# A change to a kernel

A Trainium2 kernel in Tile for eight cores. Each change is traced through the code before it is run; then its result is given, and at the end why.

## The inputs

From the reference program:

~~~python
D_MODEL = 2048
BATCH = 1
SEQ = 256
DEPTH = 2
DIFF_HEADS = 8
DIFF_HD = 64
DIFF_VD = 2 * DIFF_HD
DIFF_W = DIFF_HEADS * DIFF_VD
Q_BLOCK = 128
ROPE_THETA = 10000.0
LRU_W = 512
LRU_BLOCKS = 8
LRU_BD = LRU_W // LRU_BLOCKS
CONV_W = 4
LRU_C = 8.0
GLA_HEADS = 4
GLA_DK = 64
GLA_DV = 128
GLA_KW = GLA_HEADS * GLA_DK
GLA_VW = GLA_HEADS * GLA_DV
GLA_RANK = 16
GLA_NORMALIZER = 16.0
GLA_CHUNK = 64
D_MIX = DIFF_W + LRU_W + GLA_VW
IN_SIZES = (DIFF_HEADS * 2 * DIFF_HD, DIFF_HEADS * 2 * DIFF_HD, DIFF_W,
            LRU_W, LRU_W,
            GLA_KW, GLA_KW, GLA_VW, GLA_VW, GLA_RANK)
N_IN = sum(IN_SIZES)
D_FF = -(-8 * D_MODEL // (3 * 256)) * 256
NORM_EPS = 1e-6
kernel_name = 'hybrid_diffattn_rglru_gla_parallel_heads'
_first_inputs = setup_float32
_narrow_inputs = setup_float32
~~~

The reference program's inputs, by name, type and shape, before any split over the cores:

~~~text
x: bfloat16 [1, 256, 2048]
pre_mix_norm: bfloat16 [2, 2048]
post_mix_norm: bfloat16 [2, 2048]
pre_ffn_norm: bfloat16 [2, 2048]
post_ffn_norm: bfloat16 [2, 2048]
w_in: bfloat16 [2, 2048, 5648]
w_out: bfloat16 [2, 2048, 2048]
lambda_q1: bfloat16 [2, 64]
lambda_k1: bfloat16 [2, 64]
lambda_q2: bfloat16 [2, 64]
lambda_k2: bfloat16 [2, 64]
diff_subln: bfloat16 [2, 128]
conv_w: bfloat16 [2, 4, 512]
conv_b: bfloat16 [2, 512]
w_rgate: bfloat16 [2, 8, 64, 64]
b_rgate: bfloat16 [2, 512]
w_igate: bfloat16 [2, 8, 64, 64]
b_igate: bfloat16 [2, 512]
lru_lambda: bfloat16 [2, 512]
w_gla_gate_up: bfloat16 [2, 16, 256]
b_gla_gate: bfloat16 [2, 256]
gla_norm: bfloat16 [2, 128]
w_ffn_gate: bfloat16 [2, 2048, 5632]
w_ffn_up: bfloat16 [2, 2048, 5632]
w_ffn_down: bfloat16 [2, 5632, 2048]
~~~

## The kernel

This version passes the check below. Parts that the changes do not touch are left out, as marked.

~~~python
import contextlib
import math
import ml_dtypes
import numpy as np
import concourse.bass as bass
from concourse import mybir
BF = mybir.dt.bfloat16
F32 = mybir.dt.float32
ACTF = mybir.ActivationFunctionType
ALU = mybir.AluOpType
AX = mybir.AxisListType
RG = [list(range(8))]
CORES = ("core_a", "core_b", "hbm")
EPS = 1e-6
_E = mybir.EngineType
MANUAL = {_E.PE, _E.Activation, _E.DVE, _E.Pool}
def input_shard_spec():
    return {
        "w_ffn_gate": (None, None, CORES),
        "w_ffn_up": (None, None, CORES),
        "w_ffn_down": (None, CORES, None),
        "conv_w": (None, None, CORES),
        "conv_b": (None, CORES),
        "b_rgate": (None, CORES),
        "b_igate": (None, CORES),
        "lru_lambda": (None, CORES),
        "w_rgate": (None, CORES, None, None),
        "w_igate": (None, CORES, None, None),
        "w_gla_gate_up": (None, None, ("core_a", "core_b")),
        "b_gla_gate": (None, ("core_a", "core_b")),
        "gla_norm": (None, "hbm"),
    }
def _tables():
    p = np.arange(128)
    pos = np.arange(256, dtype=np.float32)
    i = (p % 64) % 32
    inv = (10000.0 ** (-(2.0 * i).astype(np.float32) / 64.0)).astype(np.float32)
    ang = pos[None, :] * inv[:, None]
    cos, sin = np.cos(ang), np.sin(ang)
    cs = np.stack([cos * 0.125, cos, sin * 0.125, sin], axis=1)
    ident = np.eye(128)
    rot = np.zeros((128, 128))
    for b in (0, 64):
        for m in range(32):
            rot[b + m + 32, b + m] = -1.0
            rot[b + m, b + m + 32] = 1.0
    q = np.arange(128)
    cmask = np.where(q[None, :] <= q[:, None], 0.0, -1e30)
    gmask = ((q[:, None] // 64 == q[None, :] // 64) & (q[:, None] <= q[None, :])).astype(float)
    onesd = np.full((128, 128), 1.0 / 2048)
    onesv = np.full((128, 128), 1.0 / 128)
    bfc = np.stack([ident, rot, cmask, gmask, onesd, onesv], axis=1)
    reset = np.ones((128, 128))
    reset[:, 0] = 0.0
    reset[:, 64] = 0.0
    sgn = np.ones((128, 1))
    f32c = np.concatenate([cs.reshape(128, 1024), reset], axis=1)
    return bfc.astype(ml_dtypes.bfloat16), f32c.astype(np.float32)
def kernel(tc, ins, outs):
    nc = tc.nc
    out = outs[0]
    V, S, T, G = nc.vector, nc.scalar, nc.tensor, nc.gpsimd
    es = contextlib.ExitStack()
    with es:
        es.enter_context(nc.allow_low_precision("bf16 activations"))
        es.enter_context(nc.allow_non_contiguous_dma("weight slices"))
        cp = es.enter_context(tc.sbuf_pool(name="consts", bufs=1))
# ... lines 68 to 71 left out
        def sbt(shape, dt, tag, h=0):
            return ap_.tile(shape, dt, name=f"{tag}{h}", tag=f"{tag}{h}")
        def acc(h):
            return pp.tile([128, 512], F32, name=f"acc{h}", tag=f"acc{h}", bufs=2)
        def small(kind, h):
            return pp.tile([128, 512], F32, name=f"{kind}{h}", tag=f"{kind}{h}", bufs=1)
        xt = [sbt([128, 2048], BF, "send", h) for h in range(2)]
        for h in range(2):
            nc.sync.dma_start(out=xt[h][:], in_=ins["x"][0, 128 * h : 128 * h + 128, :])
        bfa, f32a = _tables()
        bft = nc.inline_tensor(bfa, name="bf_tables")
        f32t = nc.inline_tensor(f32a, name="f32_tables")
        bfc = cp.tile([128, 6, 128], BF, name="bfc")
        nc.scalar.dma_start(out=bfc[:], in_=bft[:])
        ident, rot, cmask, gmask, onesd, onesv = [bfc[:, i, :] for i in range(6)]
        norms = ("pre_mix_norm", "post_mix_norm", "pre_ffn_norm", "post_ffn_norm")
        v1 = [cp.tile([32, 128], BF, name=f"v1_{i}") for i in range(4)]
        nc.scalar.dma_start(out=v1[0][:], in_=ins[norms[0]].rearrange("l (a b) -> (l a) b", b=128))
        S.preload_act_table_set("natural_log_exp_and_others")
        pid = nc.sync.partition_id()
        MT = ("q", "k", "xl", "g", "v", "gv", "gx")
        wi = {m: wp.tile([128, 16, 128], BF, name=f"wi_{m}") for m in MT}
        wo = [wp.tile([128, 2, 2048], BF, name=f"wo{l}") for l in range(2)]
        wgu = [wp.tile([128, 4, 1408], BF, name=f"wgu{k}") for k in range(4)]
        wd = [wp.tile([128, 2048], BF, name=f"wd{f}") for f in range(6)]
        V.memset(wi["xl"][:, :, 80:128], 0.0)
        V.memset(wd[5][64:128, :], 0.0)
        hd = pid // 2
        par = pid % 2
        W_SRC = {
            "q": ((0, pid * 128, 128),),
# ... lines 103 to 105 left out
            "v": ((0, pid * 128 + 2048, 128),),
            "gv": ((0, pid * 64 + 4608, 64), (64, hd * 128 - par * 64 + 4672, 64)),
            "gx": ((0, pid * 64 + 5120, 64), (64, pid * 64 + 3072, 64)),
        }
        def load_win(l, m, parts=1):
            src = ins["w_in"][l].rearrange("(k p) c -> p k c", p=128)
            for dst, off, n in W_SRC[m]:
                cols = slice(5632, 5648) if off is None else bass.ds(off, n)
                np_ = parts if n == 128 else 1
                for i in range(np_):
                    ks = slice(i * 16 // np_, (i + 1) * 16 // np_)
                    nc.sync.dma_start(out=wi[m][:, ks, dst : dst + n], in_=src[:, ks, cols])
        def load_wout(l):
            nc.sync.dma_start(out=wo[l][:, 0, :], in_=ins["w_out"][l, bass.ds(pid * 128, 128), :])
            nc.sync.dma_start(out=wo[l][0:64, 1, :], in_=ins["w_out"][l, bass.ds(pid * 64 + 1536, 64), :])
            nc.sync.dma_start(out=wo[l][64:128, 1, :], in_=ins["w_out"][l, bass.ds(pid * 64 + 1024, 64), :])
        def load_gu(l, k4):
            ks = slice(4 * k4, 4 * k4 + 4)
            gs, us = [ins[n][l].rearrange("(k p) c -> p k c", p=128) for n in ("w_ffn_gate", "w_ffn_up")]
            for i in range(2):
                k2 = slice(2 * i, 2 * i + 2)
                kk = slice(4 * k4 + 2 * i, 4 * k4 + 2 * i + 2)
                nc.sync.dma_start(out=wgu[k4][:, k2, 0:704], in_=gs[:, kk, :])
                nc.sync.dma_start(out=wgu[k4][:, k2, 768:1408], in_=us[:, kk, 0:640])
            nc.sync.dma_start(out=wgu[k4][:, :, 704:768], in_=us[:, ks, 640:704])
        def load_wd(l, f):
            n = 128 if f < 5 else 64
            for c in range(2):
                cs_ = slice(1024 * c, 1024 * c + 1024)
                nc.sync.dma_start(out=wd[f][0:n, cs_], in_=ins["w_ffn_down"][l, 128 * f : 128 * f + n, cs_])
        load_win(0, "q")
        sel = cp.tile([128, 16], BF, name="sel")
        nc.sync.dma_start(out=sel[:], in_=bft[:, 0, bass.ds(pid * 16, 16)])
        load_win(0, "k")
        load_win(0, "xl")
        f32c = cp.tile([128, 1152], F32, name="f32c")
        nc.sync.dma_start(out=f32c[:], in_=f32t[:])
        cs = f32c[:, 0:1024].rearrange("p (f t) -> p f t", f=4)
        reset = f32c[:, 1024:1152]
        load_win(0, "g")
        v2 = cp.tile([32, 128], BF, name="v2")
        G.memset(v2[:], 0.0)
        nc.sync.dma_start(out=v2[2:10, 0:64], in_=ins["conv_w"].rearrange("l j c -> (l j) c"))
        for i, n in ((3, "lru_lambda"), (4, "gla_norm")):
            nc.sync.dma_start(out=v2[10 + 2 * i : 12 + 2 * i, 0:64], in_=ins[n][:, :])
        nc.sync.dma_start(out=v2[0:2, :], in_=ins["diff_subln"][:, :])
        wgate, wgb, wgup, cd, cst = [], [], [], [], []
        for l in range(2):
            wg = cp.tile([128, 128], BF, name=f"wgate{l}")
            G.memset(wg[:], 0.0)
            for c, (w, b) in enumerate((("w_rgate", "b_rgate"), ("w_igate", "b_igate"))):
                nc.sync.dma_start(out=wg[0:64, 64 * c : 64 * c + 64], in_=ins[w][l, 0])
                nc.sync.dma_start(out=wg[64:65, 64 * c : 64 * c + 64], in_=ins[b][l : l + 1, :])
            wgate.append(wg)
            wu = cp.tile([128, 128], BF, name=f"wgb{l}")
            G.memset(wu[:], 0.0)
            for c in (0, 64):
                nc.sync.dma_start(out=wu[64:80, c : c + 64], in_=ins["w_gla_gate_up"][l])
                nc.sync.dma_start(out=wu[96:97, c : c + 64], in_=ins["b_gla_gate"][l : l + 1, :])
            wgb.append(wu)
            ct = cp.tile([128, 65], BF, name=f"cst{l}")
            V.memset(ct[96:97, 64:65], 1.0)
            nc.sync.dma_start(out=ct[96:97, 0:64], in_=ins["conv_b"][l : l + 1, :])
            cst.append(ct)
        lamv = cp.tile([1, 4, 2, 64], BF, name="lamv")
        for i, n in enumerate(("lambda_q1", "lambda_k1", "lambda_q2", "lambda_k2")):
            nc.sync.dma_start(out=lamv[0:1, i, :, :], in_=ins[n].rearrange("(o l) c -> o l c", o=1))
        for m in ("v", "gv", "gx"):
            load_win(0, m)
        for i in range(1, 4):
            nc.sync.dma_start(out=v1[i][:], in_=ins[norms[i]].rearrange("l (a b) -> (l a) b", b=128))
        load_wout(0)
        for k4 in range(4):
            load_gu(0, k4)
        for f in range(6):
            load_wd(0, f)
        def const1(val, name, p=128):
            t = cp.tile([p, 1], F32, name=name)
            V.memset(t[:], val)
            return t
        epst = const1(EPS, "epst")
        one = const1(1.0, "one")
        tiny = const1(-1.2e-7, "tiny")
        onef = cp.tile([1, 128], F32, name="onef")
# ... lines 190 to 192 left out
        xl = [cp.tile([128, 259], F32, name=f"xl{l}") for l in range(2)]
        hl = [cp.tile([64, 256], F32, name=f"hl{l}") for l in range(2)]
        sst = [cp.tile([64, 128], F32, name=f"sst{l}") for l in range(2)]
        kTt = [cp.tile([128, 256], BF, name=f"kT{l}") for l in range(2)]
        vt = [[cp.tile([128, 256], BF, name=f"v{l}{h}") for h in range(2)] for l in range(2)]
        qz = [cp.tile([128, 2, 128], BF, name=f"qz{h}") for h in range(2)]
        qe = [cp.tile([128, 128], BF, name=f"qe{h}") for h in range(2)]
        ke = [cp.tile([128, 128], BF, name=f"ke{h}") for h in range(2)]
        kdz = [cp.tile([128, 2, 128], BF, name=f"kdz{h}") for h in range(2)]
        sbf = [cp.tile([128, 128], BF, name=f"sbf{h}") for h in range(2)]
        hid = [cp.tile([128, 6, 128], BF, name=f"hid{h}") for h in range(2)]
        for l in range(2):
            cd.append(cp.tile([128, 4, 128], F32, name=f"cd{l}"))
            wgup.append(cp.tile([128, 128], F32, name=f"wgup{l}"))
        for l in range(2):
            G.memset(xl[l][:], 0.0)
            G.memset(xl[l][96:97, :], 1.0)
        for h in range(2):
            G.memset(qz[h][:], 0.0)
        G.memset(cd[0][:], 0.0)
        for h in range(2):
            for t in (qe, ke, kdz, sbf):
                G.memset(t[h][64:128], 0.0)
            G.memset(kdz[h][0:64], 0.0)
        G.memset(cd[1][:], 0.0)
        for h in range(2):
            G.memset(hid[h][64:128, 5, :], 0.0)
        wv = [cp.tile([128, 2, 16], F32, name=f"wv{i}") for i in range(4)]
        def vec_t(i, ps):
            T.matmul(ps, v1[i][:], ident[0:32, 0:32], start=True, stop=True)
            V.tensor_copy(wv[i][:].rearrange("p a b -> p (a b)"), ps)
        hT = [wo[1][:, h, :].rearrange("p (k t) -> p k t", k=16) for h in range(2)]
        xT = cp.tile([128, 2, 16, 16], F32, name="xT")
        vc = cp.tile([128, 22], F32, name="vc")
        lam8 = cp.tile([64, 2], F32, name="lam8")
        lam16 = cp.tile([64, 2], F32, name="lam16")
        nlam = cp.tile([128, 2], F32, name="nlam")
        subw = cp.tile([128, 2], F32, name="subw")
        hrecv = [xp.tile([128, 8, 256], BF, name=f"hrecv{h}") for h in range(2)]
        arecv = [xp.tile([128, 8, 256], BF, name=f"arecv{h}") for h in range(2)]
# ... lines 233 to 235 left out
        es.enter_context(tc.manual_schedule(engines=MANUAL))
        def xchg(dst, src, **kw):
            s = cc.sems[next(sem_i)]
            inc = cc.remote_dma_broadcast_einops(dst, src, remote_sem=s, **kw)
            cc.wait_inc(s, inc, acquire=[dst])
        def ag(dst, src):
            xchg(dst, src, repeat="R P F -> S P R F")
        def a2a(dst, src):
            xchg(dst, src, rearrange="R P S F -> S P R F")
        F = {}
        R = [0]
        def done(*key):
            F[key] = R[0]
        def need(*keys, delay=0):
            while any(k not in F or F[k] + delay > R[0] for k in keys):
                yield False
        def run(light, heavy):
            stall = 0
            while light or heavy:
# ... lines 255 to 270 left out
                assert stall < 200, [n for n, _ in light + heavy]
        def bct(ap, n=16):
            return ap.unsqueeze(2).to_broadcast([128, ap.shape[1], n])
        def bcd(ap):
            return ap.unsqueeze(1).to_broadcast([128, 16, 16])
        def first_norm(h):
            x = xt[h]
            ms = sbt([128, 2], F32, "fms", h)
            S.activation(wo[1][:, h, 0:1024], x[:, 0:1024], ACTF.Square, accum_out=ms[:, 0:1])
            V.tensor_tensor_reduce(wo[1][:, h, 1024:2048], x[:, 1024:2048], x[:, 1024:2048], 1.0, 0.0, ALU.mult, ALU.add, ms[:, 1:2])
            if h == 0:
                vec_t(0, small("at", 0)[:, 0:32])
            yield True
            rs = sbt([128, 2], F32, "frs", h)
            V.tensor_tensor(rs[:, 0:1], ms[:, 0:1], ms[:, 1:2], ALU.add)
            yield True
            S.activation(rs[:, 0:1], rs[:, 0:1], ACTF.Ln, bias=epst[:], scale=1.0 / 2048)
            yield True
            S.activation(rs[:, 0:1], rs[:, 0:1], ACTF.Exp, scale=-0.5)
            yield True
            dg = sbt([128, 2, 128], BF, "fdg", h)
            rh = sbt([128, 1], BF, "frh", h)
            V.tensor_copy(rh[:], rs[:, 0:1])
            V.tensor_tensor(rs[:, 1:2], rs[:, 0:1], rh[:], ALU.subtract)
            for i in range(2):
                V.tensor_scalar(dg[:, i, :], ident, rs[:, i : i + 1], None, ALU.mult)
            yield True
            for q in range(4):
                ps = acc(q % 2)[:].rearrange("p (k t) -> p k t", k=4)
                for i in range(4):
                    for j in range(2):
                        k = 4 * q + i
                        T.matmul(ps[:, i, :], x[:, 128 * k : 128 * k + 128], dg[:, j, :], start=i == 0 and j == 0, stop=j == 1, skip_group_check=True)
                if q % 2 == 0:
                    V.tensor_tensor(hT[h][:, 4 * q : 4 * q + 4, :], ps, bct(wv[0][:, 0, 4 * q : 4 * q + 4], 128), ALU.mult)
                else:
                    for i in range(4):
                        k = 4 * q + i
                        S.activation(hT[h][:, k, :], ps[:, i, :], ACTF.Copy, scale=wv[0][:, 0, k : k + 1])
                yield True
            done("h", 0, h)
        def setup_params():
            ps = small("g", 1)
            T.matmul(ps[:, 0:22], v2[0:22, :], ident[0:22, 0:22], start=True, stop=True)
            V.tensor_copy(vc[:], ps[:, 0:22])
            yield True
            for l in range(2):
                for j in range(4):
                    V.tensor_scalar(cd[l][0:64, j, 0:64], ident[0:64, 0:64], vc[0:64, 2 + 4 * l + j : 3 + 4 * l + j], None, ALU.mult)
                V.tensor_copy(cd[l][96:97, 3, 0:65], cst[l][96:97, :])
                G.tensor_copy(wgup[l][:], wgb[l][:])
                yield True
            lt = cp.tile([64, 2], F32, name="lt")
            S.activation(lt[:], vc[0:64, 16:18], ACTF.Abs)
            S.activation(lt[:], lt[:], ACTF.Exp, scale=-1.0)
            S.activation(lt[:], lt[:], ACTF.Ln, bias=one[0:64, :])
            V.scalar_tensor_tensor(lam8[:], vc[0:64, 16:18], 0.0, lt[:], ALU.min, ALU.subtract)
            V.tensor_scalar(lam8[:], lam8[:], 8.0, None, ALU.mult)
            V.tensor_scalar(lam16[:], lam8[:], 2.0, None, ALU.mult)
            yield True
            lp = cp.tile([1, 2, 2, 64], F32, name="lp")
            V.tensor_tensor(lp[:], lamv[:, 0::2, :, :], lamv[:, 1::2, :, :], ALU.mult)
            ls = cp.tile([1, 2, 2], F32, name="ls")
            V.reduce_sum(ls[:], lp[:], axis=AX.X)
            S.activation(ls[:], ls[:], ACTF.Exp)
            nl = cp.tile([1, 2], F32, name="nl")
            V.tensor_tensor(nl[:], ls[:, 1, :], ls[:, 0, :], ALU.subtract)
            for l in range(2):
                li = 0.8 - 0.6 * math.exp(-0.3 * l)
                V.tensor_scalar(nl[:, l : l + 1], nl[:, l : l + 1], -li, None, ALU.add)
            nlps = small("g", 0)
            T.matmul(nlps[:, 0:2], onef[:], nl[:], start=True, stop=True)
            V.tensor_copy(nlam[:], nlps[:, 0:2])
            for l in range(2):
                li = 0.8 - 0.6 * math.exp(-0.3 * l)
                V.tensor_scalar(subw[:, l : l + 1], vc[:, l : l + 1], 1.0 - li, None, ALU.mult)
            done("params")
        def setup_residual():
            yield from need(("h", 0, 1))
            ps = small("g", 1)
            for i in range(1, 4):
                vec_t(i, ps[:, 32 * i : 32 * i + 32])
            yield True
            ps = small("g", 0)
            for h in range(2):
                for d in range(16):
                    c = 256 * h + 16 * d
                    T.matmul(ps[:, c : c + 16], xt[h][:, 128 * d : 128 * d + 128], sel[:], start=True, stop=True, skip_group_check=True)
            V.tensor_copy(xT[:].rearrange("p h d t -> p (h d t)"), ps[:])
            done("residual")
            yield True
        def hk(l, h, k):
            return hrecv[h][:].rearrange("p r (d t) -> p r d t", d=16)[:, :, k, :]
        pj = {}
        def proj_alloc(l, h):
            a1 = acc(h)
            a0 = acc(h)
            pj[l, h] = (a0, a1)
        REG = {"q": (0, 0), "k": (0, 1), "g": (0, 2), "xl": (1, 0), "v": (1, 1), "gv": (1, 2), "gx": (1, 3)}
        FIRST = ("q", "xl")
        def proj_m(l, h, m):
            b, i = REG[m]
            o = pj[l, h][b][:, 128 * i : 128 * i + 128]
            for k in range(16):
                mv = hT[h][:, k, :] if l == 0 else hk(l, h, k)
                T.matmul(o, wi[m][:, k, :], mv, start=k == 0 and m in FIRST, stop=k == 15, skip_group_check=True)
                if k == 7:
                    yield True
            done("pj", l, h, m)
            yield True
        def proj0():
            yield from need(("h", 0, 0))
            for h in range(2):
                proj_alloc(0, h)
            for m in MT:
                for h in range(2):
                    yield from need(("h", 0, h))
                    yield from proj_m(0, h, m)
                yield False
                yield False
        def proj(l, h):
            yield from need(("h", l, h), delay=6)
            proj_alloc(l, h)
            for m in MT:
                yield from proj_m(l, h, m)
        yT, gsT, epT, oth = {}, {}, {}, {}
# ... lines 397 to 408 left out
        def get_y(l, h):
            if (l, h) not in yT:
                yT[l, h] = sbt([128, 2, 128], BF, "yT", h)
            return yT[l, h]
        def attn(l, h):
            hs = slice(128 * h, 128 * h + 128)
            yield from need(("pj", l, h, "q"), ("pj", l, h, "k"))
            a0 = pj[l, h][0][:].rearrange("p (m t) -> p m t", m=4)
            qkb = sbt([128, 2, 128], BF, "qkb", h)
            S.copy(qkb[:], a0[:, 0:2, :])
            t1 = sbt([128, 2, 128], F32, "t1", h)
            V.tensor_tensor(t1[:], a0[:, 0:2, :], cs[:, 0:2, hs], ALU.mult)
            yield True
            at = small("at", h)
            rps = at[:, 0:256].rearrange("p (m t) -> p m t", m=2)
            T.matmul(rps, rot, qkb[:], start=True, stop=True)
            yield True
            t2 = sbt([128, 2, 128], F32, "t2", h)
# ... lines 427 to 469 left out
            V.scalar_tensor_tensor(get_y(l, h)[:, 0, :], o, subw[:, l : l + 1], r[:], ALU.mult, ALU.mult)
            done("y0", l, h)
            yield True
        def values(l, h):
            yield from need(("pj", l, h, "v"))
            a1 = pj[l, h][1]
            vTb = sbt([128, 2, 128], BF, "vTb", h)
            S.copy(vTb[:, 0, :], a1[:, 128:256])
            yield from need(("pj", l, h, "gv"))
            S.copy(vTb[:, 1, :], a1[:, 256:384])
            yield True
            yield from need(("ot", l, h))
            ps = oth[l, h][:, 256:512]
            for i in range(2):
                T.matmul(ps[:, 128 * i : 128 * i + 128], vTb[:, i, :], ident, start=True, stop=True, skip_group_check=True)
            yield True
            V.tensor_copy(vt[l][h][:], ps)
            done("vv", l, h)
            yield True
        def gates(l, h):
            yield from need(("pj", l, h, "gx"))
            a1 = pj[l, h][1]
            gg = sbt([128, 128], F32, "gg", h)
            S.copy(gg[:], a1[:, 384:512])
            oth[l, h] = acc(h)
            done("ot", l, h)
            yield True
            c2 = 2.0 * math.sqrt(2.0 / math.pi)
            ar = sbt([128, 128], F32, "ar", h)
# ... lines 499 to 518 left out
            yield True
        def xl_evac(l, h):
            yield from need(("pj", l, h, "xl"))
            S.copy(xl[l][0:80, 3 + 128 * h : 131 + 128 * h], pj[l, h][1][0:80, 0:128])
            done("xl", l, h)
            yield True
        def gla(l, h):
            yield from need(("xl", l, h))
            if l == 0:
                yield from need(("params",))
            sl = slice(3 + 128 * h, 131 + 128 * h)
            g = small("g", h)
            z = g[:, 0:128]
            T.matmul(z, wgup[l][:], xl[l][:, sl], start=True, stop=True)
# ... lines 533 to 545 left out
            yield True
            ep = sbt([128, 128], F32, "ep", h)
            S.activation(ep[:], bc[:], ACTF.Exp, scale=sgn16[:])
            yield True
            yield from need(("pj", l, h, "g"))
            a0 = pj[l, h][0]
            V.scalar_tensor_tensor(qe[h][0:64, :], a0[0:64, 256:384], 0.125, ep[0:64, :], ALU.mult, ALU.mult)
            V.tensor_tensor(ke[h][0:64, :], a0[64:128, 256:384], ep[64:128, :], ALU.mult)
            yield True
            tps, kps = g[:, 128:256], g[:, 0:64]
            T.matmul(tps, ke[h][:], qe[h][:], start=True, stop=True, skip_group_check=True)
            T.matmul(kps, ke[h][:], ident[:, 0:64], start=True, stop=True, skip_group_check=True)
            yield True
# ... lines 559 to 610 left out
            V.scalar_tensor_tensor(get_y(l, h)[0:64, 1, :], gp[0:64, :], vc[0:64, 18 + l : 19 + l], r[:], ALU.mult, ALU.mult)
            done("y1", l, h)
            yield True
        def lru(l, h):
            yield from need(("xl", l, h), ("ot", l, h))
            if l == 0:
                yield from need(("params",))
            ot = oth[l, h]
            xc, gt = ot[:, 0:128], ot[:, 128:256]
            for j in range(4):
                b0 = 128 * h + j
                T.matmul(xc, cd[l][:, j, :], xl[l][:, b0 : b0 + 128], start=j == 0, stop=j == 3, skip_group_check=True)
            yield True
            xcb = sbt([128, 128], BF, "xcb", h)
            S.copy(xcb[:], xc)
            yield True
            T.matmul(gt, wgate[l][:], xcb[:], start=True, stop=True, skip_group_check=True)
            yield True
            sg = sbt([128, 128], F32, "sg", h)
            V.tensor_scalar(sg[:], gt, -44.0, None, ALU.max)
            yield True
            S.activation(sg[:], sg[:], ACTF.Exp, scale=-1.0)
            yield True
            S.activation(sg[:], sg[:], ACTF.Ln, bias=one[:])
            yield True
            S.activation(sg[:], sg[:], ACTF.Exp, scale=-1.0)
            yield True
            em = sbt([64, 128], F32, "em", h)
            S.activation(em[:], sg[0:64, :], ACTF.Exp, scale=lam16[:, l : l + 1], bias=tiny[0:64, :])
            u = sbt([64, 128], F32, "u", h)
            V.tensor_tensor(u[:], xc[0:64, :], sg[64:128, :], ALU.mult)
            yield True
            S.activation(em[:], em[:], ACTF.Ln, scale=-1.0, bias=one[0:64, :])
            yield True
            S.activation(em[:], em[:], ACTF.Exp, scale=0.5)
            yield True
            aa = sbt([64, 128], F32, "aa", h)
            S.activation(aa[:], sg[0:64, :], ACTF.Exp, scale=lam8[:, l : l + 1])
            V.tensor_tensor(u[:], u[:], em[:], ALU.mult)
            yield True
            hs = slice(128 * h, 128 * h + 128)
            if h == 1:
                yield from need(("hl", l))
            init = 0.0 if h == 0 else hl[l][:, 127:128]
            V.tensor_tensor_scan(hl[l][:, hs], aa[:], u[:], init, ALU.mult, ALU.add)
            if h == 0:
                done("hl", l)
            yield True
            yield from need(("gs", l, h))
            V.tensor_tensor(get_y(l, h)[64:128, 1, :], hl[l][:, hs], gsT[l, h][64:128, :], ALU.mult)
            done("y2", l, h)
            yield True
        ecnt = [0]
        def evac(dst, src):
            ecnt[0] += 1
            if ecnt[0] % 2:
                V.tensor_copy(dst, src)
            else:
                S.copy(dst, src)
        def evac_part(sd, a, d4):
            evac(
                sd[:, :, 4 * d4 : 4 * d4 + 4, :].rearrange("p s d t -> p d s t"),
                a[:].rearrange("p (d s t) -> p d s t", d=4, s=8),
            )
# ... lines 675 to 688 left out
        def ffn(l, h):
# ... lines 690 to 692 left out
            def bank():
                banks[0] += 1
                return acc((banks[0] + 1) % 2)
# ... lines 696 to 764 left out
            evac_part(sd, a, 3)
            a2a(arecv[h][:], sd[:].rearrange("p s d t -> p s (d t)"))
            done("down", l, h)
        def stat_rstd(src, ps, h):
            sq = sbt([128, 16, 16], BF, "sq", h)
            S.activation(sq[:], src, ACTF.Square)
            yield True
            T.matmul(ps, onesd, sq[:].rearrange("p d t -> p (d t)"), start=True, stop=True, skip_group_check=True)
            yield True
            ms = sbt([128, 16], F32, "ms", h)
            V.reduce_sum(ms[:], ps.rearrange("p (d t) -> p t d", d=16), axis=AX.X)
            yield True
            rs = sbt([128, 16], F32, "rs", h)
            S.activation(rs[:], ms[:], ACTF.Ln, bias=epst[:])
            yield True
            S.activation(rs[:], rs[:], ACTF.Exp, scale=-0.5)
            yield True
            return rs
        def boundary(l, h, kind):
# ... lines 784 to 790 left out
            yield True
            p3 = ps.rearrange("p (d t) -> p d t", d=16)
            t = sbt([128, 16, 16], F32, "resid", h)
            V.tensor_tensor(t[:], p3, bct(wv[1 + 2 * kind][:, l, :]), ALU.mult)
            rs = yield from stat_rstd(p3, g[:, 256:512], h)
            V.tensor_tensor(t[:], t[:], bcd(rs[:]), ALU.mult)
            yield True
            last = kind == 1 and l == 1
# ... lines 799 to 819 left out
        def finish_out(h):
# ... lines 821 to 823 left out
            for q in range(4):
# ... lines 825 to 832 left out
                yield True
        def reload():
            yield from need(("pj", 0, 1, "gx"))
            for m in MT:
                load_win(1, m, 2)
            load_wout(1)
            yield True
            yield from need(("gu", 0, 1))
            for k4 in range(4):
                load_gu(1, k4)
            yield True
            yield from need(("down", 0, 1))
            for f in range(6):
                load_wd(1, f)
            yield True
        light, heavy = [], []
        light += [("norm0", first_norm(0)), ("norm1", first_norm(1)), ("setup", setup_params()), ("setup", setup_residual()), ("reload", reload())]
        heavy += [("proj0", proj0())]
        for l in range(2):
            for h in range(2):
# ... lines 853 to 865 left out
~~~

## The check

Each version is built for the chip and then run in the instruction-level simulator with its race detector on. The run must end, and the outputs must be finite and agree with the reference within bounds. A version can fail by a data race, a semaphore race, a deadlock, NaN or inf, wrong values, a read of memory that it has not written, or a refusal by the build. The simulator fills memory that was never written with NaN and refuses most reads of bytes that still belong to an earlier tile. Tile gives a tile its slot at its first write; tiles of one tag take their slots in the order in which the code first writes them, while other ready work may be reordered; a deadlock over slots is found when the kernel is built. The race detector takes semaphore waits and drains, with what follows from them, as order. Queue order serves between TensorE's matmuls and transposes, except in the row-tile case below; on another engine it does not order a compute instruction's write after an earlier compute instruction's read, whatever the distance. It also counts as data races, when nothing orders them, two engines on one PSUM bank and 32-partition quadrant, reads included; two matmuls from different row tiles of one tiling mode into one bank and quadrant; and two Pool instructions in which different Q7 cores both read or both write the same 16 partitions, the cores being counted from each operand's start partition. A wait on an engine's compute instruction covers its earlier compute instructions. Most reads of SBUF or PSUM bytes last written under another tensor's name are refused, padding included.

## Change 1, to the kernel above

~~~diff
--- before.py
+++ after.py
@@ -13,6 +13,8 @@
 CORES = ("core_a", "core_b", "hbm")
 EPS = 1e-6
 _E = mybir.EngineType
+SYNC = mybir.DependencyInfo(mybir.DependencyClass.Sync, mybir.DependencyReason.DATA)
+IN_FLIGHT = 3
 MANUAL = {_E.PE, _E.Activation, _E.DVE, _E.Pool}
 def input_shard_spec():
     return {
@@ -37,7 +39,7 @@
     inv = (10000.0 ** (-(2.0 * i).astype(np.float32) / 64.0)).astype(np.float32)
     ang = pos[None, :] * inv[:, None]
     cos, sin = np.cos(ang), np.sin(ang)
-    cs = np.stack([cos * 0.125, cos, sin * 0.125, sin], axis=1)
+    tab = np.concatenate([cos[:32], sin[:32]], axis=1)
     ident = np.eye(128)
     rot = np.zeros((128, 128))
     for b in (0, 64):
@@ -47,15 +49,8 @@
     q = np.arange(128)
     cmask = np.where(q[None, :] <= q[:, None], 0.0, -1e30)
     gmask = ((q[:, None] // 64 == q[None, :] // 64) & (q[:, None] <= q[None, :])).astype(float)
-    onesd = np.full((128, 128), 1.0 / 2048)
-    onesv = np.full((128, 128), 1.0 / 128)
-    bfc = np.stack([ident, rot, cmask, gmask, onesd, onesv], axis=1)
-    reset = np.ones((128, 128))
-    reset[:, 0] = 0.0
-    reset[:, 64] = 0.0
-    sgn = np.ones((128, 1))
-    f32c = np.concatenate([cs.reshape(128, 1024), reset], axis=1)
-    return bfc.astype(ml_dtypes.bfloat16), f32c.astype(np.float32)
+    bfc = np.stack([ident, rot, cmask, gmask], axis=1)
+    return bfc.astype(ml_dtypes.bfloat16), tab.astype(np.float32)
 def kernel(tc, ins, outs):
     nc = tc.nc
     out = outs[0]
@@ -76,17 +71,18 @@
         def small(kind, h):
             return pp.tile([128, 512], F32, name=f"{kind}{h}", tag=f"{kind}{h}", bufs=1)
         xt = [sbt([128, 2048], BF, "send", h) for h in range(2)]
-        for h in range(2):
-            nc.sync.dma_start(out=xt[h][:], in_=ins["x"][0, 128 * h : 128 * h + 128, :])
+        nc.sync.dma_start(out=xt[0][:], in_=ins["x"][0, 0:128, :])
         bfa, f32a = _tables()
         bft = nc.inline_tensor(bfa, name="bf_tables")
         f32t = nc.inline_tensor(f32a, name="f32_tables")
-        bfc = cp.tile([128, 6, 128], BF, name="bfc")
+        bfc = cp.tile([128, 4, 128], BF, name="bfc")
         nc.scalar.dma_start(out=bfc[:], in_=bft[:])
-        ident, rot, cmask, gmask, onesd, onesv = [bfc[:, i, :] for i in range(6)]
+        ident, rot, cmask, gmask = [bfc[:, i, :] for i in range(4)]
+        cst32 = sbt([128, 2, 256], F32, "p", 1)[:].rearrange("p a b -> p (a b)")[0:32, :]
         norms = ("pre_mix_norm", "post_mix_norm", "pre_ffn_norm", "post_ffn_norm")
         v1 = [cp.tile([32, 128], BF, name=f"v1_{i}") for i in range(4)]
         nc.scalar.dma_start(out=v1[0][:], in_=ins[norms[0]].rearrange("l (a b) -> (l a) b", b=128))
+        nc.scalar.dma_start(out=cst32, in_=f32t[:])
         S.preload_act_table_set("natural_log_exp_and_others")
         pid = nc.sync.partition_id()
         MT = ("q", "k", "xl", "g", "v", "gv", "gx")
@@ -95,7 +91,10 @@
         wgu = [wp.tile([128, 4, 1408], BF, name=f"wgu{k}") for k in range(4)]
         wd = [wp.tile([128, 2048], BF, name=f"wd{f}") for f in range(6)]
         V.memset(wi["xl"][:, :, 80:128], 0.0)
-        V.memset(wd[5][64:128, :], 0.0)
+        onesd = cp.tile([128, 128], BF, name="onesd")
+        V.memset(onesd[:], 1.0 / 2048)
+        onesv = cp.tile([128, 128], BF, name="onesv")
+        V.memset(onesv[:], 1.0 / 128)
         hd = pid // 2
         par = pid % 2
         W_SRC = {
@@ -107,6 +106,12 @@
             "gv": ((0, pid * 64 + 4608, 64), (64, hd * 128 - par * 64 + 4672, 64)),
             "gx": ((0, pid * 64 + 5120, 64), (64, pid * 64 + 3072, 64)),
         }
+        loads = []
+        def wdma(dst, src):
+            i = nc.sync.dma_start(out=dst, in_=src)
+            if len(loads) >= IN_FLIGHT:
+                tc.add_manual_dep(i.ins, loads[-IN_FLIGHT].ins.name, SYNC, reason="paced loads")
+            loads.append(i)
         def load_win(l, m, parts=1):
             src = ins["w_in"][l].rearrange("(k p) c -> p k c", p=128)
             for dst, off, n in W_SRC[m]:
@@ -114,71 +119,63 @@
                 np_ = parts if n == 128 else 1
                 for i in range(np_):
                     ks = slice(i * 16 // np_, (i + 1) * 16 // np_)
-                    nc.sync.dma_start(out=wi[m][:, ks, dst : dst + n], in_=src[:, ks, cols])
+                    (nc.sync.dma_start if l == 0 else wdma)(wi[m][:, ks, dst : dst + n], src[:, ks, cols])
         def load_wout(l):
-            nc.sync.dma_start(out=wo[l][:, 0, :], in_=ins["w_out"][l, bass.ds(pid * 128, 128), :])
-            nc.sync.dma_start(out=wo[l][0:64, 1, :], in_=ins["w_out"][l, bass.ds(pid * 64 + 1536, 64), :])
-            nc.sync.dma_start(out=wo[l][64:128, 1, :], in_=ins["w_out"][l, bass.ds(pid * 64 + 1024, 64), :])
+            wdma(wo[l][:, 0, :], ins["w_out"][l, bass.ds(pid * 128, 128), :])
+            wdma(wo[l][0:64, 1, :], ins["w_out"][l, bass.ds(pid * 64 + 1536, 64), :])
+            wdma(wo[l][64:128, 1, :], ins["w_out"][l, bass.ds(pid * 64 + 1024, 64), :])
         def load_gu(l, k4):
             ks = slice(4 * k4, 4 * k4 + 4)
             gs, us = [ins[n][l].rearrange("(k p) c -> p k c", p=128) for n in ("w_ffn_gate", "w_ffn_up")]
             for i in range(2):
                 k2 = slice(2 * i, 2 * i + 2)
                 kk = slice(4 * k4 + 2 * i, 4 * k4 + 2 * i + 2)
-                nc.sync.dma_start(out=wgu[k4][:, k2, 0:704], in_=gs[:, kk, :])
-                nc.sync.dma_start(out=wgu[k4][:, k2, 768:1408], in_=us[:, kk, 0:640])
-            nc.sync.dma_start(out=wgu[k4][:, :, 704:768], in_=us[:, ks, 640:704])
+                wdma(wgu[k4][:, k2, 0:704], gs[:, kk, :])
+                wdma(wgu[k4][:, k2, 768:1408], us[:, kk, 0:640])
+            wdma(wgu[k4][:, :, 704:768], us[:, ks, 640:704])
         def load_wd(l, f):
             n = 128 if f < 5 else 64
             for c in range(2):
                 cs_ = slice(1024 * c, 1024 * c + 1024)
-                nc.sync.dma_start(out=wd[f][0:n, cs_], in_=ins["w_ffn_down"][l, 128 * f : 128 * f + n, cs_])
+                wdma(wd[f][0:n, cs_], ins["w_ffn_down"][l, 128 * f : 128 * f + n, cs_])
         load_win(0, "q")
-        sel = cp.tile([128, 16], BF, name="sel")
-        nc.sync.dma_start(out=sel[:], in_=bft[:, 0, bass.ds(pid * 16, 16)])
-        load_win(0, "k")
-        load_win(0, "xl")
-        f32c = cp.tile([128, 1152], F32, name="f32c")
-        nc.sync.dma_start(out=f32c[:], in_=f32t[:])
-        cs = f32c[:, 0:1024].rearrange("p (f t) -> p f t", f=4)
-        reset = f32c[:, 1024:1152]
-        load_win(0, "g")
-        v2 = cp.tile([32, 128], BF, name="v2")
-        G.memset(v2[:], 0.0)
-        nc.sync.dma_start(out=v2[2:10, 0:64], in_=ins["conv_w"].rearrange("l j c -> (l j) c"))
-        for i, n in ((3, "lru_lambda"), (4, "gla_norm")):
-            nc.sync.dma_start(out=v2[10 + 2 * i : 12 + 2 * i, 0:64], in_=ins[n][:, :])
-        nc.sync.dma_start(out=v2[0:2, :], in_=ins["diff_subln"][:, :])
-        wgate, wgb, wgup, cd, cst = [], [], [], [], []
-        for l in range(2):
-            wg = cp.tile([128, 128], BF, name=f"wgate{l}")
-            G.memset(wg[:], 0.0)
-            for c, (w, b) in enumerate((("w_rgate", "b_rgate"), ("w_igate", "b_igate"))):
-                nc.sync.dma_start(out=wg[0:64, 64 * c : 64 * c + 64], in_=ins[w][l, 0])
-                nc.sync.dma_start(out=wg[64:65, 64 * c : 64 * c + 64], in_=ins[b][l : l + 1, :])
-            wgate.append(wg)
-            wu = cp.tile([128, 128], BF, name=f"wgb{l}")
-            G.memset(wu[:], 0.0)
-            for c in (0, 64):
-                nc.sync.dma_start(out=wu[64:80, c : c + 64], in_=ins["w_gla_gate_up"][l])
-                nc.sync.dma_start(out=wu[96:97, c : c + 64], in_=ins["b_gla_gate"][l : l + 1, :])
-            wgb.append(wu)
-            ct = cp.tile([128, 65], BF, name=f"cst{l}")
-            V.memset(ct[96:97, 64:65], 1.0)
-            nc.sync.dma_start(out=ct[96:97, 0:64], in_=ins["conv_b"][l : l + 1, :])
-            cst.append(ct)
-        lamv = cp.tile([1, 4, 2, 64], BF, name="lamv")
-        for i, n in enumerate(("lambda_q1", "lambda_k1", "lambda_q2", "lambda_k2")):
-            nc.sync.dma_start(out=lamv[0:1, i, :, :], in_=ins[n].rearrange("(o l) c -> o l c", o=1))
-        for m in ("v", "gv", "gx"):
+        nc.sync.dma_start(out=xt[1][:], in_=ins["x"][0, 128:256, :])
+        for m in ("k", "xl", "g", "v", "gv", "gx"):
             load_win(0, m)
-        for i in range(1, 4):
-            nc.sync.dma_start(out=v1[i][:], in_=ins[norms[i]].rearrange("l (a b) -> (l a) b", b=128))
         load_wout(0)
         for k4 in range(4):
             load_gu(0, k4)
         for f in range(6):
             load_wd(0, f)
+        v2 = cp.tile([32, 128], BF, name="v2")
+        G.memset(v2[:], 0.0)
+        wgt = cp.tile([128, 2, 128], BF, name="wgate")
+        G.memset(wgt[:], 0.0)
+        wgb = cp.tile([128, 2, 64], BF, name="wgb")
+        G.memset(wgb[:], 0.0)
+        cst = cp.tile([128, 2, 65], BF, name="cst")
+        V.memset(cst[96:97, :, 64:65], 1.0)
+        lamv = cp.tile([1, 4, 2, 64], BF, name="lamv")
+        pdma = nc.gpsimd.dma_start
+        pdma(out=v2[2:10, 0:64], in_=ins["conv_w"].rearrange("l j c -> (l j) c"))
+        for i, n in ((3, "lru_lambda"), (4, "gla_norm")):
+            pdma(out=v2[10 + 2 * i : 12 + 2 * i, 0:64], in_=ins[n][:, :])
+        pdma(out=v2[0:2, :], in_=ins["diff_subln"][:, :])
+        pdma(out=cst[96:97, :, 0:64], in_=ins["conv_b"][:, :].unsqueeze(0))
+        pdma(out=wgb[64:80, :, :], in_=ins["w_gla_gate_up"].rearrange("l r c -> r l c"))
+        pdma(out=wgb[96:97, :, :], in_=ins["b_gla_gate"][:, :].unsqueeze(0))
+        for c, (w, b) in enumerate((("w_rgate", "b_rgate"), ("w_igate", "b_igate"))):
+            pdma(out=wgt[0:64, :, 64 * c : 64 * c + 64], in_=ins[w][:, 0].rearrange("l c d -> c l d"))
+            pdma(out=wgt[64:65, :, 64 * c : 64 * c + 64], in_=ins[b][:, :].unsqueeze(0))
+        for i, n in enumerate(("lambda_q1", "lambda_k1", "lambda_q2", "lambda_k2")):
+            pdma(out=lamv[0:1, i, :, :], in_=ins[n][:, :].unsqueeze(0))
+        sel = cp.tile([128, 16], BF, name="sel")
+        pid_g = nc.gpsimd.partition_id()
+        pdma(out=sel[:], in_=bft[:, 0, bass.ds(pid_g * 16, 16)])
+        for i in range(1, 4):
+            pdma(out=v1[i][:], in_=ins[norms[i]].rearrange("l (a b) -> (l a) b", b=128))
+        wgate = [wgt[:, l, :] for l in range(2)]
+        wgup, cd = [], []
         def const1(val, name, p=128):
             t = cp.tile([p, 1], F32, name=name)
             V.memset(t[:], val)
@@ -204,19 +201,36 @@
         for l in range(2):
             cd.append(cp.tile([128, 4, 128], F32, name=f"cd{l}"))
             wgup.append(cp.tile([128, 128], F32, name=f"wgup{l}"))
-        for l in range(2):
-            G.memset(xl[l][:], 0.0)
-            G.memset(xl[l][96:97, :], 1.0)
+        V.memset(xl[0][:], 0.0)
+        V.memset(xl[0][96:97, :], 1.0)
         for h in range(2):
-            G.memset(qz[h][:], 0.0)
-        G.memset(cd[0][:], 0.0)
-        for h in range(2):
-            for t in (qe, ke, kdz, sbf):
-                G.memset(t[h][64:128], 0.0)
-            G.memset(kdz[h][0:64], 0.0)
-        G.memset(cd[1][:], 0.0)
-        for h in range(2):
-            G.memset(hid[h][64:128, 5, :], 0.0)
+            V.memset(qz[h][:], 0.0)
+        rep32 = cp.tile([32, 4, 32], F32, name="rep32")
+        V.tensor_copy(rep32[:], ident[0:32, 0:32].unsqueeze(1).to_broadcast([32, 4, 32]))
+        cst_ = cp.tile([128, 4, 256], F32, name="cs")
+        cs = cst_[:]
+        reset_t = cp.tile([128, 128], F32, name="reset")
+        reset = reset_t[:]
+        def late_memsets():
+            yield True
+            V.memset(reset[:], 1.0)
+            V.memset(reset[:, 0:1], 0.0)
+            V.memset(reset[:, 64:65], 0.0)
+            V.memset(cd[0][:], 0.0)
+            for h in range(2):
+                for t in (qe, ke, kdz, sbf):
+                    V.memset(t[h][64:128], 0.0)
+                V.memset(kdz[h][0:64], 0.0)
+            yield True
+            V.memset(cd[1][:], 0.0)
+            yield True
+            V.memset(xl[1][:], 0.0)
+            V.memset(xl[1][96:97, :], 1.0)
+            yield True
+            V.memset(wd[5][64:128, :], 0.0)
+            for h in range(2):
+                V.memset(hid[h][64:128, 5, :], 0.0)
+            done("memsets")
         wv = [cp.tile([128, 2, 16], F32, name=f"wv{i}") for i in range(4)]
         def vec_t(i, ps):
             T.matmul(ps, v1[i][:], ident[0:32, 0:32], start=True, stop=True)
@@ -295,6 +309,7 @@
             for i in range(2):
                 V.tensor_scalar(dg[:, i, :], ident, rs[:, i : i + 1], None, ALU.mult)
             yield True
+            done(f"n{h}")
             for q in range(4):
                 ps = acc(q % 2)[:].rearrange("p (k t) -> p k t", k=4)
                 for i in range(4):
@@ -310,6 +325,8 @@
                 yield True
             done("h", 0, h)
         def setup_params():
+            yield from need(("h", 0, 1))
+            yield from late_memsets()
             ps = small("g", 1)
             T.matmul(ps[:, 0:22], v2[0:22, :], ident[0:22, 0:22], start=True, stop=True)
             V.tensor_copy(vc[:], ps[:, 0:22])
@@ -317,8 +334,11 @@
             for l in range(2):
                 for j in range(4):
                     V.tensor_scalar(cd[l][0:64, j, 0:64], ident[0:64, 0:64], vc[0:64, 2 + 4 * l + j : 3 + 4 * l + j], None, ALU.mult)
-                V.tensor_copy(cd[l][96:97, 3, 0:65], cst[l][96:97, :])
-                G.tensor_copy(wgup[l][:], wgb[l][:])
+                V.tensor_copy(cd[l][96:97, 3, 0:65], cst[96:97, l, :])
+                G.tensor_copy(wgup[l][:].rearrange("p (a b) -> p a b", a=2), wgb[:, l, :].unsqueeze(1).to_broadcast([128, 2, 64]))
+                if l == 0:
+                    done("cd", 0)
+                    done("cd", 1)
                 yield True
             lt = cp.tile([64, 2], F32, name="lt")
             S.activation(lt[:], vc[0:64, 16:18], ACTF.Abs)
@@ -327,6 +347,7 @@
             V.scalar_tensor_tensor(lam8[:], vc[0:64, 16:18], 0.0, lt[:], ALU.min, ALU.subtract)
             V.tensor_scalar(lam8[:], lam8[:], 8.0, None, ALU.mult)
             V.tensor_scalar(lam16[:], lam8[:], 2.0, None, ALU.mult)
+            done("lam8")
             yield True
             lp = cp.tile([1, 2, 2, 64], F32, name="lp")
             V.tensor_tensor(lp[:], lamv[:, 0::2, :, :], lamv[:, 1::2, :, :], ALU.mult)
@@ -338,6 +359,7 @@
             for l in range(2):
                 li = 0.8 - 0.6 * math.exp(-0.3 * l)
                 V.tensor_scalar(nl[:, l : l + 1], nl[:, l : l + 1], -li, None, ALU.add)
+            yield True
             nlps = small("g", 0)
             T.matmul(nlps[:, 0:2], onef[:], nl[:], start=True, stop=True)
             V.tensor_copy(nlam[:], nlps[:, 0:2])
@@ -345,8 +367,17 @@
                 li = 0.8 - 0.6 * math.exp(-0.3 * l)
                 V.tensor_scalar(subw[:, l : l + 1], vc[:, l : l + 1], 1.0 - li, None, ALU.mult)
             done("params")
+        def setup_rope():
+            ps = small("at", 1)
+            T.matmul(ps[:], rep32[:].rearrange("p a b -> p (a b)"), cst32, start=True, stop=True)
+            yield from need(("n1",))
+            for i in range(2):
+                V.tensor_copy(cs[:, 2 * i + 1, :], ps[:, 256 * i : 256 * i + 256])
+                G.tensor_scalar(cs[:, 2 * i, :], cs[:, 2 * i + 1, :], 0.125, None, ALU.mult)
+            done("rope")
+            yield True
         def setup_residual():
-            yield from need(("h", 0, 1))
+            yield from need(("params",), ("y1", 0, 1))
             ps = small("g", 1)
             for i in range(1, 4):
                 vec_t(i, ps[:, 32 * i : 32 * i + 32])
@@ -363,11 +394,9 @@
             return hrecv[h][:].rearrange("p r (d t) -> p r d t", d=16)[:, :, k, :]
         pj = {}
         def proj_alloc(l, h):
-            a1 = acc(h)
-            a0 = acc(h)
-            pj[l, h] = (a0, a1)
-        REG = {"q": (0, 0), "k": (0, 1), "g": (0, 2), "xl": (1, 0), "v": (1, 1), "gv": (1, 2), "gx": (1, 3)}
-        FIRST = ("q", "xl")
+            pj[l, h] = (acc(h), acc(h))
+        REG = {"q": (0, 0), "k": (0, 1), "xl": (0, 2), "g": (1, 0), "v": (1, 1), "gv": (1, 2), "gx": (1, 3)}
+        FIRST = ("q", "g")
         def proj_m(l, h, m):
             b, i = REG[m]
             o = pj[l, h][b][:, 128 * i : 128 * i + 128]
@@ -412,12 +441,17 @@
             return yT[l, h]
         def attn(l, h):
             hs = slice(128 * h, 128 * h + 128)
-            yield from need(("pj", l, h, "q"), ("pj", l, h, "k"))
+            yield from need(("xl", l, h))
+            if l == 0:
+                yield from need(("rope",))
             a0 = pj[l, h][0][:].rearrange("p (m t) -> p m t", m=4)
             qkb = sbt([128, 2, 128], BF, "qkb", h)
             S.copy(qkb[:], a0[:, 0:2, :])
             t1 = sbt([128, 2, 128], F32, "t1", h)
             V.tensor_tensor(t1[:], a0[:, 0:2, :], cs[:, 0:2, hs], ALU.mult)
+            oth[l, h] = acc(h)
+            done("ot", l, h)
+            done("t1", l, h)
             yield True
             at = small("at", h)
             rps = at[:, 0:256].rearrange("p (m t) -> p m t", m=2)
@@ -471,12 +505,10 @@
             done("y0", l, h)
             yield True
         def values(l, h):
-            yield from need(("pj", l, h, "v"))
+            yield from need(("pj", l, h, "gx"))
             a1 = pj[l, h][1]
             vTb = sbt([128, 2, 128], BF, "vTb", h)
-            S.copy(vTb[:, 0, :], a1[:, 128:256])
-            yield from need(("pj", l, h, "gv"))
-            S.copy(vTb[:, 1, :], a1[:, 256:384])
+            S.copy(vTb[:].rearrange("p a t -> p (a t)"), a1[:, 128:384])
             yield True
             yield from need(("ot", l, h))
             ps = oth[l, h][:, 256:512]
@@ -491,8 +523,6 @@
             a1 = pj[l, h][1]
             gg = sbt([128, 128], F32, "gg", h)
             S.copy(gg[:], a1[:, 384:512])
-            oth[l, h] = acc(h)
-            done("ot", l, h)
             yield True
             c2 = 2.0 * math.sqrt(2.0 / math.pi)
             ar = sbt([128, 128], F32, "ar", h)
@@ -519,13 +549,15 @@
             yield True
         def xl_evac(l, h):
             yield from need(("pj", l, h, "xl"))
-            S.copy(xl[l][0:80, 3 + 128 * h : 131 + 128 * h], pj[l, h][1][0:80, 0:128])
+            if l == 0:
+                yield from need(("memsets",))
+            S.copy(xl[l][0:80, 3 + 128 * h : 131 + 128 * h], pj[l, h][0][0:80, 256:384])
             done("xl", l, h)
             yield True
         def gla(l, h):
             yield from need(("xl", l, h))
             if l == 0:
-                yield from need(("params",))
+                yield from need(("cd", l))
             sl = slice(3 + 128 * h, 131 + 128 * h)
             g = small("g", h)
             z = g[:, 0:128]
@@ -547,10 +579,10 @@
             ep = sbt([128, 128], F32, "ep", h)
             S.activation(ep[:], bc[:], ACTF.Exp, scale=sgn16[:])
             yield True
-            yield from need(("pj", l, h, "g"))
-            a0 = pj[l, h][0]
-            V.scalar_tensor_tensor(qe[h][0:64, :], a0[0:64, 256:384], 0.125, ep[0:64, :], ALU.mult, ALU.mult)
-            V.tensor_tensor(ke[h][0:64, :], a0[64:128, 256:384], ep[64:128, :], ALU.mult)
+            yield from need(("pj", l, h, "gx"))
+            a0 = pj[l, h][1]
+            V.scalar_tensor_tensor(qe[h][0:64, :], a0[0:64, 0:128], 0.125, ep[0:64, :], ALU.mult, ALU.mult)
+            V.tensor_tensor(ke[h][0:64, :], a0[64:128, 0:128], ep[64:128, :], ALU.mult)
             yield True
             tps, kps = g[:, 128:256], g[:, 0:64]
             T.matmul(tps, ke[h][:], qe[h][:], start=True, stop=True, skip_group_check=True)
@@ -612,9 +644,9 @@
             done("y1", l, h)
             yield True
         def lru(l, h):
-            yield from need(("xl", l, h), ("ot", l, h))
+            yield from need(("t1", l, h))
             if l == 0:
-                yield from need(("params",))
+                yield from need(("lam8",))
             ot = oth[l, h]
             xc, gt = ot[:, 0:128], ot[:, 128:256]
             for j in range(4):
@@ -624,7 +656,7 @@
             xcb = sbt([128, 128], BF, "xcb", h)
             S.copy(xcb[:], xc)
             yield True
-            T.matmul(gt, wgate[l][:], xcb[:], start=True, stop=True, skip_group_check=True)
+            T.matmul(gt, wgate[l], xcb[:], start=True, stop=True, skip_group_check=True)
             yield True
             sg = sbt([128, 128], F32, "sg", h)
             V.tensor_scalar(sg[:], gt, -44.0, None, ALU.max)
@@ -765,9 +797,11 @@
             evac_part(sd, a, 3)
             a2a(arecv[h][:], sd[:].rearrange("p s d t -> p s (d t)"))
             done("down", l, h)
-        def stat_rstd(src, ps, h):
+        def stat_rstd(src, ps, h, after=None):
             sq = sbt([128, 16, 16], BF, "sq", h)
             S.activation(sq[:], src, ACTF.Square)
+            if after:
+                after()
             yield True
             T.matmul(ps, onesd, sq[:].rearrange("p d t -> p (d t)"), start=True, stop=True, skip_group_check=True)
             yield True
@@ -791,8 +825,9 @@
             yield True
             p3 = ps.rearrange("p (d t) -> p d t", d=16)
             t = sbt([128, 16, 16], F32, "resid", h)
-            V.tensor_tensor(t[:], p3, bct(wv[1 + 2 * kind][:, l, :]), ALU.mult)
-            rs = yield from stat_rstd(p3, g[:, 256:512], h)
+            def tw():
+                V.tensor_tensor(t[:], p3, bct(wv[1 + 2 * kind][:, l, :]), ALU.mult)
+            rs = yield from stat_rstd(p3, small("at", h)[:, 0:256], h, tw)
             V.tensor_tensor(t[:], t[:], bcd(rs[:]), ALU.mult)
             yield True
             last = kind == 1 and l == 1
@@ -846,7 +881,7 @@
                 load_wd(1, f)
             yield True
         light, heavy = [], []
-        light += [("norm0", first_norm(0)), ("norm1", first_norm(1)), ("setup", setup_params()), ("setup", setup_residual()), ("reload", reload())]
+        light += [("norm0", first_norm(0)), ("norm1", first_norm(1)), ("rope", setup_rope()), ("setup", setup_params()), ("setup", setup_residual()), ("reload", reload())]
         heavy += [("proj0", proj0())]
         for l in range(2):
             for h in range(2):
~~~

### Trace

1. The diff, hunk by hunk:
   - `_tables`: cos/sin become a [32,512] table; bfc goes from 6 to 4 blocks.
   - `cst32` borrows a tile of tag `p1`.
   - `onesd`, `onesv` become memset tiles.
   - `wdma` paces loads by manual dependencies.
   - Parameter loads move to the Pool queue; `wgt`, `wgb`, `cst` hold both layers.
   - Pool memsets move to VectorE, some into `late_memsets`.
   - `setup_rope` rebuilds `cs` through PSUM tag `at1`.
   - `setup_params` waits for `("h",0,1)` and marks `cd`, `lam8`; `setup_residual` waits for `params` and `("y1",0,1)`.
   - Projections: `xl` goes to bank a0, `g` to a1; `oth` is taken in `attn`.
   - `values`, `gla`, `lru` get new waits; `stat_rstd` uses tag `at`.

2. Does the rope table come out right? `rep32[k, a, b]` is ident[k, b], so the stationary operand is 32×128 with a one where column m has m%32 = k. The output is `tab[m%32, n]`, 512 fp32 columns, exactly one bank. The old index was `(p % 64) % 32`, which equals p%32. Copies go to `cs[:, 1]` (cos) and `cs[:, 3]` (sin); Pool then makes `cs[:, 0]` and `cs[:, 2]` by 0.125 from SBUF. Pool never touches PSUM here, which the Trainium skill forbids. The four positions match the old stack.

3. Who writes `cst32` before its read? A DMA on the scalar queue fills [0:32] with 512 columns, and the matmul reads the same 32 partitions under the same tile. Its slot is free after that matmul. `attn(0,1)` comes later, gated by `("rope",)`, so the `p1` order is table, then attention.

4. Keys: `done(f"n{h}")` stores `("n1",)`, and `need(("n1",))` asks for it. `("rope",)`, `("memsets",)`, `("lam8",)`, `("cd",0)` match likewise.

5. Packed parameters. `wgb[64:80]` takes `l r c -> r l c`, [16,2,64]; row 96 takes the bias [1,2,64]. `G.tensor_copy` broadcasts 64 columns twice into 128, as the old two loads did. `wgt[0:64, :, 64c:64c+64]` takes [64,2,64]; row 64 takes the bias. `cst[96:97, l, :]` has 64 bias columns and the 1.0 at column 64, both written. `lamv` gets [1,2,64]. `v2` rows 20:22 stay at the memset zero and rows 0:20 match the `vc` uses. All the loads are bf16 copies without a cast. Each memset precedes its DMA in code order, so Tile orders the overlap.

6. Are the late memsets late for a reader? `xl_evac(0,h)` waits for `memsets`; `gla` waits for `xl` and `cd`; `attn` waits for `xl`. So qe, ke, kdz, sbf, reset and cd are all written first. `hid[64:128,5]` and `wd[5][64:128]` are set in that same generator, before the first FFN. `qz` and `xl[0]` are set at once. `xl[1]` and `cd[1]` are filled before layer 1. The wd memset touches rows 64:128 and the load rows 0:64, so they are disjoint.

7. Projection banks. MT order is q, k, xl, g, v, gv, gx. In a0, q at k=0 starts and clears the bank's bits; k and xl then find clear bits and overwrite before accumulating. In a1, g starts first, then v, gv, gx. `FIRST = ("q", "g")` fits. The readers follow: `xl_evac` takes a0 256:384, `gla` takes a1 0:128, `gates` a1 384:512, `values` a1 128:384 as one copy into vTb's 256 contiguous columns. No printed reader is left at an old place.

8. Can `oth` deadlock tag `acc{h}` with two slots? a0 is first written by q. `oth` is first written by `lru`, which needs `t1`. By then qkb, t1 and the xl copy, the printed readers of a0, have been issued, and no printed projection writes a0 afterwards. If `oth` is written before a1, `oth` takes the free slot and a1 takes a0's once it is released; the other order gives a1 one slot and `oth` the released one. Neither waits on work behind itself. `first_norm(1)` also writes acc(0); a1 is written only after `("h",0,1)`. This closes.

9. Tag `g0`, one slot. `gla(0,0)` now waits for `("cd",0)` instead of `params`, while `setup_params` still takes `small("g", 0)` for `nlps` later. If gla wrote z first, the `nlps` matmul would wait for a slot that later gla matmuls, behind it on PE, must release. Count steps from `("h",0,1)`: `late_memsets` yields at four points, then vc, cd for l=0, cd for l=1, lam8, and the added yield before `nlps`, so nlps is issued about nine steps on.

10. Against that, gla needs `xl`. `proj0` must pass q for two halves, k for two halves and xl for half 0, each two yields True: ten, plus four yields of False. Both norms run side by side, so `("h",0,0)` gives it little head start. At one heavy step a round the xl copy comes no sooner than about step ten, and z after it. Then nlps is written first and releases g0 by the `nlam` copy. The round policy is in the left-out lines of `run`, so this rests on a small margin, not on a wait.

11. `setup_residual` takes g1 after `y1` of (0,1), whose gla has then issued its printed use of g1. It takes g0 without naming `("y1",0,0)`; half 0 starts earlier on the same chain. `boundary` has left-out opening lines, so its wait for `residual` is not visible. The `at1` order is rope, then `attn(0,1)`; rope is gated on by the latter.

12. `stat_rstd` in tag `at`: the matmul writes 256 columns, reduce_sum reads them, and the slot is free. `tw` emits the VectorE read of p3 after the ScalarE Square on the same bank; Tile serializes such a same-bank pair of two engines within one tile. onesd is 1/2048 and onesv 1/128, both exact in bf16.

13. `lru(0,h)` waits for `lam8`, after both lam tiles and all of cd are written. `attn` uses `subw` and perhaps `nlam`, whose waits are partly left out; params end a few steps after memsets, while attention is long. Tile still orders a writer issued first.

14. Paced loads: each load depends on the one three earlier, always earlier in code and on the same queue, so no cycle arises from the pacing alone. Layer-1 loads wait for readers of the old contents, which never need a later load. The DMA semaphores are Tile's own.

15. Space: f32c (4608 bytes) becomes cs plus reset (4096 + 512); bfc falls by 512 and onesd/onesv add 512; rep32 adds 512; the packed weights shrink wgb. The growth is small.

16. Weighing: data flow, banks and operands close. The riskiest new access is `nlps` in `g0` beside `gla(0,0)`; its closing line is `need(("pj", l, h, "xl"))` in `xl_evac`, whose projection takes longer than the setup steps. A deadlock there is possible only if `run` advances heavy work faster. The forecast is a pass.

Verdict before the run: it passes the check (chance of passing: 64 in 100).

### Result

The version deadlocked.

~~~text
concourse.bass_interp.DeadlockException: Deadlock detected!
Tile send0_3467 (needed by I-3477, InstTensorCopy from kernel.py::699) is waiting for a slot of tag 'send0' (without tag= or offset=, a tile's tag is its name) of pool 'acts' (bufs=1); all of that tag's slots are held by send0_109.
Tile acc0_3542 (needed by I-3543, InstMatmult from kernel.py::716) is waiting for a slot of tag 'acc0' (without tag= or offset=, a tile's tag is its name) of pool 'psum' (bufs=2); all of that tag's slots are held by acc0_3468, acc0_3505.
If the tiles on a line above must be live at the same time, raise bufs= for their tag or give some of them another tag.
Core 0, ins I-3485, InstTensorTensor from kernel.py::641 deadlocked waiting for instruction I-3477, InstTensorCopy from kernel.py::699 to start in instruction I-3485
Core 0, ins I-3522, InstTensorScalarPtr from kernel.py::643 deadlocked waiting for instruction I-3485, InstTensorTensor from kernel.py::641 to complete in instruction I-3522
Core 0, ins I-3544, InstMatmult from kernel.py::716 deadlocked waiting for instruction I-3543, InstMatmult from kernel.py::716 to start in instruction I-3544
Core 0, ins I-3545, InstMatmult from kernel.py::716 deadlocked waiting for instruction I-3544, InstMatmult from kernel.py::716 to start in instruction I-3545
Core 0, ins I-3548, InstMatmult from kernel.py::716 deadlocked waiting for instruction I-3544, InstMatmu
~~~

## Trying a fix

The first line says that `send0_3467`, first written by the evacuation copy I-3477, waits for `send0_109`, the tile `xt[0]`. The second says that matmul I-3543 needs tag `acc0`, held by `acc0_3468` and `acc0_3505`; their evacuations likely wait for that send tile. The last reader of `xt[0]` is the `sel` matmul in `setup_residual`. The change moved that generator from `("h", 0, 1)` to `("params",), ("y1", 0, 1)`. Half 0's output projection starts before half 1's `y1`, so the releasing matmuls stand behind I-3543 on TensorE. The same holds for `xt[1]`. A repair can issue the residual reads before any send tile, yet outside the life of a `gla` tile in `g0` or `g1`. Restoring the early wait, and making `setup_params` wait for `residual` before marking `cd`, supplies both. The message is cut.

~~~diff
--- before.py
+++ after.py
@@ -328,4 +328,5 @@
             yield from need(("h", 0, 1))
             yield from late_memsets()
+            yield from need(("residual",))
             ps = small("g", 1)
             T.matmul(ps[:, 0:22], v2[0:22, :], ident[0:22, 0:22], start=True, stop=True)
@@ -378,5 +379,5 @@
             yield True
         def setup_residual():
-            yield from need(("params",), ("y1", 0, 1))
+            yield from need(("h", 0, 1))
             ps = small("g", 1)
             for i in range(1, 4):
~~~

The residual matmuls release both `xt` tiles before `cd` is marked, so before any `gla` or output projection of layer 0. Both uses of `g0` and `g1` there are written and read within one step, and no tile or byte is added. `late_memsets` yields four times, so the added wait should cost no round. The `nlps` tile in `g0` beside `gla(0,0)` still rests on step counts, and a later fault may have been hidden; a pass is likely. Chance of passing: 80 in 100.

The patched version passed the check.

The run confirms that issuing the residual reads early removes the cycle. The patched version was not run on a chip. The patch cures the fault but gives up postponing the residual work, and parameter setup now also waits for `sel` and the `v1` loads. That second wait was not tested alone. That half 0's output projection starts before half 1's `y1` was a guess at left-out lines, but the message bears it out. `kernel.py::643` is the write to `get_y(l, h)[0:64, 1, :]` just before `done("y1", l, h)`, and I-3522 there waits, through I-3485, for the evacuation copy I-3477. It can hardly be half 0's, since half 0's projection needs its own `y1` first. That the same holds for `xt[1]` is not shown: the message names only `send0`, and half 1's output projection itself needs half 1's `y1`. `nlps` beside `gla(0,0)` still has no wait.

## Why change 1 failed

The rule comes from Tile and the message: a one-slot tag passes on only after the old tile's last reader, and that reader must not stand behind the waiter, either in the manual order of one engine or through a chain of waits across engines. Before the change, `need(("h", 0, 1))` protected these lines, because the `sel` matmuls were then likely issued before half 0's output projection.

On a chip. The build stops while the instructions are being ordered, so no program exists and nothing reaches a chip.

On a chip. The build stops while the instructions are being ordered, so no program exists and nothing reaches a chip.

The trace in hindsight. Step 11 failed. It examined `setup_residual` after `need(("params",), ("y1", 0, 1))` only for tags `g0`, `g1` and the `residual` key. The matmul there also reads `xt[h]`, and the kernel prints `sbt([128, 2048], BF, "send", h)`: an input tile under a tag named for outgoing data, beside `evac_part(sd, ...)` and `a2a(..., sd[...])`. Asking when `xt[0]` dies, and noting that a half-0 slot now waited on a half-1 event, would have shown the cycle as likely, though the allocation of `sd` is not printed.

Step 8 covered `acc` slots but assumed that every evacuation could proceed.

The `g0` worry of steps 9 and 10 is not this fault: the patched version keeps `nlps` and the `("cd", l)` wait, and passed. The recounted sums of steps 10 and 15 hold. Step 16's closing line for `nlps` did not order it, as step 10 had already admitted.

To carry over. When a change postpones a generator that reads an early tile, find that tile's tag and slot count, and check that its last read does not stand behind the first write of the tile that takes its slot, either in one engine's manual order or through a chain of waits across engines.
